# A change to a kernel

A Trainium2 kernel in raw Bass. Each change is traced through the code before it is run; then its result is given, and at the end why.

## The inputs

From the reference program:

~~~python
D_MODEL = 1024
BATCH = 1
SEQ = 512
DEPTH = 1
DEC_BATCH = 1
DEC_SEQ = 64
PAST_LEN = 128
CHUNK = 64
H_M = 4
HD_M = 128
D_M = H_M * HD_M
CONV_W = 4
H_FOX = 8
HD_FOX = 64
D_FOX = H_FOX * HD_FOX
FOX_BLOCK = 128
H_MEM = 4
HD_MEM = 128
D_MEM = H_MEM * HD_MEM
N_MEM = 256
N_BRANCH = 3
SPLIT_SIZES = (D_M, D_M, D_M, D_M, H_M, H_M, D_FOX, D_FOX, D_FOX, H_FOX, D_MEM, N_BRANCH * D_MODEL)
N_IN = 4 * D_M + 2 * H_M + 3 * D_FOX + H_FOX + D_MEM + N_BRANCH * D_MODEL
PEER_HEADS = 8
PEER_DQ = 256
N_KEYS = 128
N_EXPERTS = N_KEYS * N_KEYS
PEER_TOPK = 16
PEER_BLOCK = 256
EPS = 1e-6
kernel_name = 'hybrid_mlstm_fox_peer_stream'
~~~

The reference program's inputs, by name, type and shape:

~~~text
x_prompt: float32 [1, 512, 1024]
x_sample: float32 [1, 64, 1024]
mem_prompt: float32 [1, 256, 1024]
cache_fox_k: float32 [1, 1, 128, 8, 64]
cache_fox_v: float32 [1, 1, 128, 8, 64]
cache_fox_lf: float32 [1, 1, 128, 8]
state_mlstm_c: float32 [1, 1, 4, 128, 128]
state_mlstm_n: float32 [1, 1, 4, 128]
state_mlstm_m: float32 [1, 1, 4]
state_conv: float32 [1, 1, 3, 1024]
cache_mem_k: float32 [1, 1, 256, 4, 128]
cache_mem_v: float32 [1, 1, 256, 4, 128]
norm_mix: float32 [1, 1024]
w_in: float32 [1, 1024, 7184]
conv_w: float32 [1, 4, 1024]
conv_b: float32 [1, 1024]
b_m_i: float32 [1, 4]
b_m_f: float32 [1, 4]
norm_m_head: float32 [1, 512]
b_fox_f: float32 [1, 8]
norm_mem: float32 [1, 1024]
w_mem_kv: float32 [1, 1024, 1024]
w_up_m: float32 [1, 512, 1024]
w_up_f: float32 [1, 512, 1024]
w_up_c: float32 [1, 512, 1024]
w_out: float32 [1, 1024, 1024]
norm_ffn: float32 [1, 1024]
peer_wq: float32 [1, 1024, 2048]
peer_keys: float32 [1, 8, 2, 128, 128]
peer_u: float32 [1, 16384, 1024]
peer_v: float32 [1, 16384, 1024]
norm_final: float32 [1024]
~~~

## The kernel

This version passes the check below. Parts that the changes do not touch are left out, as marked.

~~~python
from contextlib import ExitStack
import concourse.bass as bass
from concourse import mybir
F32 = mybir.dt.float32
BF16 = mybir.dt.bfloat16
U32 = mybir.dt.uint32
ALU = mybir.AluOpType
ACT = mybir.ActivationFunctionType
AX = mybir.AxisListType
P = 128
D = 1024
KT = D // P
TP, TS = 512, 64
T = TP + TS
HALF = T // 2
NTT = 5
NMEM = 256
PAST = 128
HM, HF, HC = 4, 8, 4
# ... lines 20 to 22 left out
NPH = 8
NKEY = 128
TOPK = 16
NHC = NPH * 2
NCH = 128
GRP = 4
NG = NCH // GRP
# ... lines 30 to 39 left out
N_PROJ, N_GATE = 16, N_JP * 2 * NB
# ... lines 41 to 43 left out
U_PEER = U_WQ + NHC
U_V = U_PEER + NCH
RAW, RING = 4, 8
MQ, MK, FQ, FK, CQ, MO = 0, 4, 8, 12, 16, 20
FILL_SLOTS = [MO + k for k in range(4)] + [FQ + k for k in range(12)]
PRE_TILES = 4
FV_BANKS = {2: 0, 3: 1, 0: 4, 1: 5}
# ... lines 51 to 54 left out
LEAD = 6
GATE_SLOTS = 8
C_MIX, C_FFN, C_FIN, C_MEM, C_HEAD, C_CW, C_CB, C_ZB, C_IB = 0, 8, 16, 24, 32, 36, 68, 76, 77
N_PAR = 78
NSP = P
TD = T - NSP
NST = TOPK * NPH
NX = 16
TDX = TD - NX
XHALF = NX
N_XG = P // 2 // NX
RG = 6
NFT = 4
HP = P // 2
LH = NPH // 2
BODY = RING
# ... lines 71 to 81 stand in the diff
DVE_FIRST = 4
NBK = 6
LOADS_X = 100
X_DOT, X_GELU, X_COMB = 4, 64, 72
FIRST_W = {5: (0,), 6: (1,), 7: (2, 3)}
# ... lines 87 to 92 left out
def extras_before(c, first):
    return min(max((c - first + 1) // 2, 0), NX)
# ... lines 95 to 100 left out
def attention_items():
    items = [("fox", 2 * hp + hh, qi) for hp in range(HF // 2) for qi in range(NTT) for hh in range(2)]
    return items + [("mem", h, qi) for h in range(HC) for qi in range(NTT)]
# ... lines 104 to 111 left out
def out_index(i):
    nf = HF * NTT
    return i // 2 if i < nf else nf // 2 + i - nf
def norms_before(t):
# ... lines 116 to 119 left out
    h, first = (t - PRE_TILES) // 3, (t - PRE_TILES) % 3 == 0
    return max(h - 1, 0) if first else h
# ... lines 122 to 125 left out
def gate_pieces(i):
    n, first, total = (HF + HC) * NTT, 6 * N_PROJ + LEAD, 6 * N_GATE - LEAD
    return range(first + total * i // n, first + total * (i + 1) // n)
def gate_halves(i):
    return [p // 3 for p in gate_pieces(i) if p % 3 == 2]
def row_chunk(s):
# ... lines 132 to 142 left out
    during = N_STEP * DOTS_TWO // 2
    if d < during:
        return J_G * BODY + 2 + d * 2 * BODY // (DOTS_TWO * G_BODY)
# ... lines 146 to 150 left out
def program(nc, a, o):
    ctx = ExitStack()
    with ctx:
# ... lines 154 to 165 left out
        def sem(name):
            return ctx.enter_context(nc.semaphore(name))
        ps = ctx.enter_context(nc.psum_tensor("ps", [P, 8, 512], F32))
        xT = sb("xT", [P, KT, T], F32)
# ... lines 170 to 175 left out
        par = sb("par", [P, N_PAR], F32)
        ones = sb("ones", [P, P], F32)
        ident = sb("ident", [P, P], F32)
# ... lines 179 to 187 left out
        rx = sb("rx", [P, 2, NTT], F32)
        tails = sb("tails", [P, 2, KT, 3], F32)
        tot = sb("tot", [P, 2, NTT], F32)
        rT = sb("rT", [P, 2, NFT + 1], F32)
        ARENA = used[0]
# ... lines 193 to 201 left out
        mv = sb("mv", [P, NTT, 512], F32)
        fv = sb("fv", [P, NTT, 512], F32)
# ... lines 204 to 226 left out
        cS = sb("cS", [P, NTT, HM], F32)
# ... lines 228 to 245 left out
        GSB = P * TBLK * 4
# ... lines 247 to 276 left out
        hot1 = sb("hot1", [P, 2, GT // 2, P, 2], BF16)
        hot2 = sb("hot2", [P, 2, GT // 2, P, 2], BF16)
        hot_hi = sb("hot_hi", [P, 2, GT // 2, P, 2], BF16)
        hot_lo = sb("hot_lo", [P, 2, GT // 2, P, 2], BF16)
# ... lines 281 to 283 left out
        rowf = sb("rowf", [P, NST], F32)
        rowi = sb("rowi", [P, NST], U32)
        dots = place("dots", causal_at, [P, NST], F32)
        acts = place("acts", identb_at, [P, NST], F32)
        share = sb("share", [P, NST], F32)
        wsp = sb("wsp", [P, NST], F32)
        hb = sb("hb", [P, 2, TD], F32)
# ... lines 291 to 297 left out
        sel = sb("sel", [P, NX], F32)
        assert used[0] <= nc.sbuf_usable_end, used[0] - nc.sbuf_usable_end
        used[0] = LATE
        W_hi = sb("W_hi", [P, RING, TD], BF16)
        W_lo = sb("W_lo", [P, RING, TD], BF16)
        Gb = [sb("Gb0", [P, NBK, GRP, TBLK], F32)]
        Hb = [sb("Hb0", [P, GRP, TD], F32)]
        wb = sb("wb", [P, 2, TD], F32)
        assert used[0] <= HOT_END
        fin_y = place("fin_y", ARENA, [P, KT, T], F32)
        fin_sq = place("fin_sq", ARENA + GSB, [P, KT, T], F32)
        used[0] = ACT_HI
        Gb.append(sb("Gb1", [P, NBK, GRP, TBLK], F32))
        Hb.append(sb("Hb1", [P, GRP, TD], F32))
        accS = sb("accS", [P, D], F32)
        assert used[0] <= ACT_HI + 2 * KT * T * 2
        gd = nc.dram_tensor("gd", (NBK, P, NCH, TBLK), F32, kind="Internal").ap()
        hd = nc.dram_tensor("hd", (NG, P, GRP, TD), F32, kind="Internal").ap()
        gz = nc.dram_tensor("gz", (N_GATE, P, T), F32, kind="Internal").ap()
        raw_loaded = [sem(f"raw_loaded{i}") for i in range(RAW)]
        hi_ready, lo_ready, unit_used = sem("hi_ready"), sem("lo_ready"), sem("unit_used")
# ... lines 319 to 321 left out
        n_sq, n_add, n_ssq, n_rms, n_inv = sem("n_sq"), sem("n_add"), sem("n_ssq"), sem("n_rms"), sem("n_inv")
        n_scaled, n_hi, n_lo = sem("n_scaled"), sem("n_hi"), sem("n_lo")
# ... lines 324 to 349 left out
        v_ready, acc_done = sem("v_ready"), sem("acc_done")
        half_kept, tok_turned, rows_known = sem("half_kept"), sem("tok_turned"), sem("rows_known")
        rows_in = [sem(f"rows_in{i}") for i in range(RG)]
        dot_done, acts_done, wsp_done = sem("dot_done"), sem("acts_done"), sem("wsp_done")
        comb_done, sp_ready = sem("comb_done"), sem("sp_ready")
        r2_spread, r2_kept, xr_ready, h_scaled, h_hi, h_lo = (
            sem("r2_spread"), sem("r2_kept"), sem("xr_ready"), sem("h_scaled"), sem("h_hi"), sem("h_lo"))
        x_hi, x_lo, r0_spread, r0_kept = sem("x_hi"), sem("x_lo"), sem("r0_spread"), sem("r0_kept")
# ... lines 358 to 364 stand in the diff
        def _(sp):
            def load(src, slot, first, need):
                if not first:
                    sp.wait_ge(lo_ready, need)
                sp.dma_start(raw[:, slot, :], src).then_inc(raw_loaded[slot], 16)
            sp.dma_start(par[:, :], a["par"]).then_inc(par_in, 16)
            sp.wait_ge(x_in[2], 16)
            for n in range(2, RAW):
                load(a["units"][n], n, True, 0)
            sp.dma_start(mem_x[:, :, :], a["memT"]).then_inc(mem_in, 16)
            with sp.Fori(1, U_PEER // RAW) as i:
# ... lines 376 to 379 left out
            with sp.Fori(0, NCH // RAW) as i:
                for k in range(RAW):
                    load(a["u_units"][i * RAW + k], (U_PEER + k) % RAW, False, i * RAW + (U_PEER + k - RAW + 1))
            for k in range(GRP):
                load(a["v_units"][k], (U_V + k) % RAW, False, U_V + k - RAW + 1)
            def load_gh(g, pg, need):
                if need is not None:
                    sp.wait_ge(w_mul, need)
                sp.dma_start(Gb[pg][:, :, :, :].rearrange("e b c t -> e b (c t)"),
                             gd[:, :, bass.ds(g * GRP, GRP), :].rearrange("b e c t -> e b (c t)")).then_inc(gh_in[pg], 16)
                sp.dma_start(Hb[pg][:, :, :].rearrange("e c t -> e (c t)"),
                             hd[bass.ds(g, 1)].rearrange("o e c t -> (o e) (c t)")).then_inc(gh_in[pg], 16)
            def load_group(g, pg):
                load_gh(g, pg, (g - 1) * GRP)
                for k in range(GRP):
                    load(a["v_units"][g * GRP + k], (U_V + k) % RAW, False, g * GRP + (U_V + k - RAW + 1))
            for b in range(2):
                sp.wait_ge(b_written[b], NBK // 2 * PIECES * 16)
            sp.wait_ge(b_evac, N_STEP)
            for b in range(2):
                sp.wait_ge(h_written[b], 8 * (NCH - 2 * GRP))
            load_gh(0, 0, None)
            for k in range(GRP, 2 * GRP):
                load(a["v_units"][k], (U_V + k) % RAW, False, U_V + k - RAW + 1)
            sp.wait_ge(unit_used, U_V)
            load_gh(1, 1, None)
            with sp.Fori(0, (NG - 4) // 2) as i:
                for b in range(2):
                    load_group(i * 2 + 2 + b, b)
            for b in range(2):
# ... lines 410 to 419 stand in the diff
            pool.memset(ident[:, :], 0.0).then_inc(filled, 1)
            pool.memset(identb[:, :], 0.0).then_inc(filled, 1)
            pool.memset(causal[:, :], 1.0).then_inc(filled, 1)
            pool.memset(maskneg[:, :], 0.0).then_inc(filled, 1)
            pool.memset(epsb[:, :], EPS).then_inc(consts, 1)
# ... lines 425 to 429 left out
            for m in (ident, identb):
# ... lines 431 to 436 left out
            def low_half(n, k):
                pool.wait_ge(hi_ready, n + 1)
                pool.tensor_tensor(w_lo[:, k % RING, :], raw[:, k % RAW, :], w_hi[:, k % RING, :],
                                   ALU.subtract).then_inc(lo_ready, 1)
            def scaled_row(k):
                pool.wait_ge(r2_kept, 1)
                pool.tensor_tensor(proj[:, 8 + k, :], xT[:, k, :], wk[:, 1, :], ALU.mult).then_inc(xr_ready, 1)
            def scaled_low(k):
                pool.wait_ge(h_hi, k + 1)
                pool.wait_ge(h_scaled, k + 1)
                pool.tensor_tensor(act_lo[:, k, 0:TD], proj[:, 8 + k, 0:TD], act_hi[:, k, 0:TD], ALU.subtract).then_inc(h_lo, 1)
            pool.wait_ge(lo_ready, DVE_FIRST)
            pool.wait_ge(n_add, 2 * (KT - 1))
            for n in range(DVE_FIRST, RING):
                low_half(n, n)
            with pool.Fori(1, U_WQ // RING) as i:
# ... lines 453 to 461 left out
            def fetch(s, table, free=None, index=None):
                if free is not None:
                    pool.wait_ge(*free)
                pool.indirect_dma_start(out=rows[:, s % RG, :], out_offset=None, in_=table,
                                        in_offset=bass.IndirectOffsetOnAxis(ap=rowi[:, s:s + 1] if index is None else index, axis=0))\
# ... lines 467 to 473 stand in the diff
                        pool.wait_ge(rows_known, 1)
                    fetch(s, a["u_rows"], (dot_done, s - RG + 1) if s >= RG else None)
                if LOADS_X <= c < LOADS_X + 2 * N_XG:
                    half, g = divmod(c - LOADS_X, N_XG)
                    pool.wait_ge(x_known, 2)
                    at, to = half * HP + HP - NX, half * HP + g * NX
                    pool.dma_start(xin[to:to + NX, :, :], xpair[at:at + NX, :, g * NX:(g + 1) * NX]).then_inc(x_moved, 16)
            def fetch_v(n, table, index):
                fetch(NST + n, table, (comb_done, n - RG + 1) if n >= RG else (dot_done, NST + n - RG + 1), index)
            for c in range(NCH):
                fetch_v(n_main(c), v_rows, rowi[:, c:c + 1])
                i = (c - X_DOT) // 2
                if c == X_DOT + 2 * i and 0 <= i < NX:
                    if i == 0:
                        pool.wait_ge(rowx_known, 1)
                    fetch_v(n_dot(i), a["u_rows"], rowx[:, i:i + 1])
# ... lines 490 to 495 stand in the diff
                rows = slice(i * KT // 4, (i + 1) * KT // 4)
                act.dma_start(xT[:, rows, :], a["xT"][:, rows, :]).then_inc(x_in[i], 16)
                if i == 0:
                    act.dma_start(raw[:, 0, :], a["units"][0]).then_inc(raw_loaded[0], 16)
            act.dma_start(raw[:, 1, :], a["units"][1]).then_inc(raw_loaded[1], 16)
            def load_small():
# ... lines 502 to 506 left out
                act.dma_start(m0b[:, :], a["m0"].broadcast_to((P, HM))).then_inc(small_in, 16)
# ... lines 508 to 511 left out
            def square(x, sq, ready=None, tiles=range(KT)):
                for k in tiles:
                    if ready:
                        act.wait_ge(*ready(k))
                    act.activation(sq[:, k, :], x[:, k, :], ACT.Square).then_inc(n_sq, 1)
# ... lines 517 to 520 left out
            def high(i, h, hi):
                for k in range(KT):
                    act.wait_ge(n_scaled, KT * i + k + 1)
                    act.activation(hi[:, k, :], h[:, k, :], ACT.Copy).then_inc(n_hi, 1)
            def high_half(n, k, load_count=None):
                act.wait_ge(raw_loaded[k % RAW], load_count)
                act.activation(w_hi[:, k % RING, :], raw[:, k % RAW, :], ACT.Copy).then_inc(hi_ready, 1)
# ... lines 528 to 534 left out
            for k in range(KT):
                act.wait_ge(x_in[k // (KT // 4)], 16)
                act.activation(raw_hi[:, k, :], xT[:, k, :], ACT.Copy, scale=par[:, C_MIX + k:C_MIX + k + 1]).then_inc(x_hi, 1)
                if k == 1:
                    high_unit(0)
            for n in range(1, 4):
                high_unit(n)
                square(xT, mix_sq, None, range((0, 0, 3, 6)[n], (0, 3, 6, 8)[n]))
# ... lines 543 to 546 left out
            root(0, rx[:, 0, :], ps[:, 6, 0:NTT])
# ... lines 548 to 550 left out
            act.activation(wk[:, 1, :], ps[:, 6:8, :].rearrange("p a b -> p (a b)")[:, 0:T], ACT.Copy).then_inc(r0_kept, 1)
# ... lines 552 to 567 left out
            for q in range(N_MEMK):
                act.wait_ge(unit_used, U_MEMK + q + 1)
                act.activation(mkT[:, q, :], ps[:, 2 + q % 2, 0:NMEM], ACT.Copy).then_inc(memk_evac, 1)
# ... lines 571 to 577 left out
            act.activation(mvN[:, :, :], ps[:, 4:6, :], ACT.Copy).then_inc(nat_evac, 1)
# ... lines 579 to 588 left out
            for first, buf, convs in ((U_MV, mv, (3, 4)), (U_FV, fv, (5, 6, 7))):
                if buf is fv:
                    gate_rows()
                for k in range(4):
                    high_unit(first + k + RING)
                    if k < len(convs):
                        silu(convs[k])
                for t in (2, 3, 0, 1):
                    bank = 4 + t if buf is mv else FV_BANKS[t]
                    act.activation(buf[:, t, :], ps[:, bank, :], ACT.Copy).then_inc(nat_evac, 1)
                act.activation(buf[0:TS, 4, :], ps[0:TS, 2 if buf is mv else 3, :], ACT.Copy).then_inc(nat_evac, 1)
# ... lines 600 to 603 left out
            def fill_out(x):
# ... lines 605 to 619 left out
                act.activation(dst, ps[:, 6 + half, 0:HALF], ACT.Copy).then_inc(fill_evac, 1)
# ... lines 621 to 644 left out
            def head_high(h):
                act.wait_ge(nb_dve, N_NB * h + 4)
                act.activation(proj_b[:, MO + h, 0, :], proj[:, MK + h, :], ACT.Copy).then_inc(nb_hi, 1)
# ... lines 648 to 689 left out
            def copy_turned(i):
# ... lines 691 to 696 left out
                if qi < 4:
                    act.activation(dst[:, 0:nb * P], ps[:, 2 + i % 2, 0:nb * P], ACT.Copy).then_inc(a_pt, 1)
                elif kind == "mem":
                    act.activation(dst.rearrange("p (b t) -> p b t", b=4)[:, 0:2, 0:TS],
                                   ps[:, 2 + i % 2, :].rearrange("p (b t) -> p b t", b=4)[:, 0:2, 0:TS],
                                   ACT.Copy).then_inc(a_pt, 1)
                else:
                    act.activation(dst[:, 0:TS], ps[:, 2 + i % 2, 0:TS], ACT.Copy)
                    act.activation(dst[0:TS, P:P + TS], ps[0:TS, 2 + i % 2, P:P + TS], ACT.Copy).then_inc(a_pt, 1)
            def out_high(i):
# ... lines 707 to 713 left out
                act.activation(proj_b[:, slot, 0, qi * P:qi * P + n], ps[:, 4 + out_index(i) % 2, 0:n],
                               ACT.Copy).then_inc(a_oh, 1)
# ... lines 716 to 721 left out
            for i in range(len(items)):
# ... lines 723 to 738 left out
                if i == HF * NTT + 6:
                    act.wait_ge(early_out, 5 * 16)
                    act.wait_ge(a_pv, HF * NTT)
# ... lines 742 to 752 left out
            def merged_high(j):
                act.wait_ge(g_acc, merged_count(j))
                act.activation(mg_hi[:, j, :], proj[:, acc_slot(j), :], ACT.Copy).then_inc(g_mhi, 1)
# ... lines 756 to 772 left out
            def out_high(k):
                act.wait_ge(x2_ready, k + 1)
                act.activation(xg_hi[:, k, :], xT[:, k, :], ACT.Copy, scale=par[:, C_FFN + k:C_FFN + k + 1]).then_inc(n_hi, 1)
                square(xT, proj[:, 0:KT, :], None, [k])
# ... lines 777 to 783 left out
            def keep_half(q):
                at = slice(q // (NHC // 2) * HP, (q // (NHC // 2) + 1) * HP)
                act.wait_ge(s_ready, q + 1)
                act.activation(S3[at, q % (NHC // 2), :], ps[at, 5 + 2 * (q % 2), 0:NKEY], ACT.Copy).then_inc(half_kept, 1)
            for q in range(NHC):
# ... lines 789 to 792 left out
                act.activation(qr[:, q % 2, :].rearrange("p (a b) -> p a b", a=2),
                               ps[:, 2 * (q % 2):2 * (q % 2) + 2, 0:HALF], ACT.Copy).then_inc(q_evac, 1)
                if q == 1:
                    act.wait_ge(r2_spread, 1)
                    act.activation(wk[:, 1, :], ps[:, 6:8, :].rearrange("p a b -> p (a b)")[:, 0:T], ACT.Copy).then_inc(r2_kept, 1)
                high_unit(n + RING)
                k = q - 3
                if 0 <= k < KT:
                    act.wait_ge(xr_ready, k + 1)
                    g = par[:, C_FFN + k:C_FFN + k + 1]
                    act.activation(act_hi[:, k, 0:TD], proj[:, 8 + k, 0:TD], ACT.Copy, scale=g).then_inc(h_hi, 1)
                    act.wait_ge(h_hi, k + 1)
                    act.activation(proj[:, 8 + k, :], proj[:, 8 + k, :], ACT.Copy, scale=g).then_inc(h_scaled, 1)
            for q in range(NHC - 2, NHC):
                keep_half(q)
            def chunk(j, k, first=False):
                act.wait_ge(unit_used, j * BODY + (U_PEER + k + 1))
                if not (first and k < 2):
                    act.wait_ge(h_written[k % 2], j * (16 * BODY // 2) + 16 * (k // 2))
                act.activation(hb[:, k % 2, 0:TDX], ps[:, k % 2, 0:TDX], ACT.Gelu_apprx_tanh).then_inc(gelu_done, 1)
# ... lines 813 to 816 left out
            def write_piece(blk, b, piece, evacuated):
                rows = slice(piece * (NCH // PIECES), (piece + 1) * (NCH // PIECES))
# ... lines 819 to 821 left out
            def two_bodies(it, first=False, last=False):
                for b in range(2):
                    for k in range(BODY):
                        chunk(it * 2 + (J_G + b), k)
                        if first and b == 0 and k == 1:
# ... lines 827 to 833 stand in the diff
                                           ps[:, 2 + 2 * (s % 2):4 + 2 * (s % 2), :].rearrange("p a (u k) -> p (a u) k", k=P),
                                           ACT.Copy).then_inc(b_evac, 1)
                        if b == 1 and not last:
                            write_piece(it * 2, 0, k, it * (2 * G_BODY) + G_BODY)
                        if b == 0 and not first:
                            write_piece(it * 2 - 1, 1, k, it * (2 * G_BODY))
            act.wait_ge(h_scaled, KT)
            act.activation(x_rep[:, :].rearrange("p (x q t) -> p x q t", x=KT, t=NX),
                           proj[:, 8:8 + KT, TDX:TD].unsqueeze(2).broadcast_to((P, KT, P // NX, NX)), ACT.Copy).then_inc(x_kept, 1)
            act.activation(hb[:, :, TDX:TD], ident[:, 0:2 * NX].rearrange("p (a b) -> p a b", a=2), ACT.Copy)
            for k in range(BODY):
                chunk(0, k, first=True)
            act.wait_ge(x_turned, 1)
            act.activation(x_rep[:, :], ps[:, 2:4, :].rearrange("p a b -> p (a b)"), ACT.Copy).then_inc(x_kept, 1)
            with act.Fori(1, J_G - 1) as j:
# ... lines 849 to 857 left out
            two_bodies(0, first=True)
            with act.Fori(1, NBK // 2) as it:
                two_bodies(it)
            two_bodies(NBK // 2, last=True)
            def w_high(c, slot):
                act.wait_ge(w_mul, c + 1)
                act.activation(W_hi[:, slot, :], wb[:, slot % 2, :], ACT.Copy).then_inc(w_hi_done, 1)
            for k in range(BODY):
                chunk(J_END, k)
            for k in range(BODY):
                chunk(J_END + 1, k)
                if k == 3:
                    act.wait_ge(dot_done, NST)
# ... lines 871 to 875 left out
            def v_body(i):
                for k in range(RING):
                    act.wait_ge(unit_used, i * RING + (U_V - RING + k + 1))
                    high_half(None, U_V + k, i * (16 * RING // RAW) + 16 * ((U_V + k) // RAW + 1))
                    w_high(i * RING + (k - 2), (k - 2) % RING)
            with act.Fori(1, X_GELU // RING) as i:
                v_body(i)
            act.wait_ge(comb_done, n_dot(NX - 1) + 1)
            act.activation(xtab[:, 1, :], xtab[:, 0, :], ACT.Gelu_apprx_tanh).then_inc(x_acts, 1)
            with act.Fori(X_GELU // RING, NCH // RING) as i:
                v_body(i)
            for c in range(NCH - 2, NCH):
# ... lines 888 to 893 stand in the diff
                dve.wait_ge(n_rms, i + 1)
                dve.reciprocal(rs, rs).then_inc(n_inv, 1)
                dve.wait_ge(n_inv, i + 1)
                scaled(i, x, col, rs, h, hi, lo)
            def scaled(i, x, col, rs, h, hi, lo, beside=lambda k: None):
                for k in range(KT + 1):
                    beside(k)
                    if k < KT:
                        dve.scalar_tensor_tensor(out=h[:, k, :], in0=x[:, k, :], scalar=par[:, col + k:col + k + 1],
                                                 in1=rs, op0=ALU.mult, op1=ALU.mult).then_inc(n_scaled, 1)
# ... lines 904 to 906 left out
            def add_square(i, k, sq):
                dve.wait_ge(n_sq, KT * i + k + 1)
                if k > 1:
                    dve.wait_ge(n_add, (KT - 1) * i + k - 1)
                dve.tensor_tensor(sq[:, 0, :], sq[:, 0, :], sq[:, k, :], ALU.add).then_inc(n_add, 1)
            def first_low(n):
                dve.wait_ge(hi_ready, n + 1)
                dve.tensor_tensor(w_lo[:, n, :], raw[:, n, :], w_hi[:, n, :], ALU.subtract).then_inc(lo_ready, 1)
            dve.wait_ge(par_in, 16)
            for k in range(KT):
                dve.wait_ge(x_hi, k + 1)
                dve.scalar_tensor_tensor(out=raw_lo[:, k, :], in0=xT[:, k, :], scalar=par[:, C_MIX + k:C_MIX + k + 1],
# ... lines 919 to 937 left out
            scaled(0, xT, C_MIX, ps[:, 6:8, :].rearrange("p a b -> p (a b)")[:, 0:T], mix_h, act_hi, act_lo,
# ... lines 939 to 957 left out
            for c in range(KT):
                y = wk[:, 3 + c % 2, :]
                w = [par[:, C_CW + 8 * j + c:C_CW + 8 * j + c + 1] for j in range(4)]
                if c >= 2:
                    dve.wait_ge(conv_done, c - 1)
                dve.tensor_scalar(y, proj[:, c, :], w[3], par[:, C_CB + c:C_CB + c + 1], ALU.mult,
                                  ALU.add).then_inc(conv_step, 1)
                step += 1
                for j in range(1, 4):
# ... lines 967 to 969 left out
                    last = dve.scalar_tensor_tensor(out=y[:, TP:T], in0=xs[:, c, 3 - j:3 - j + TS], scalar=w[3 - j],
# ... lines 971 to 973 left out
                if c == 0:
                    dve.wait_ge(unit_used, U_SMALL + 1)
                    row(dve.tensor_scalar(two(zrow[:, :]), ps[0:40, 0:2, 0:HALF], par[0:40, C_ZB:C_ZB + 1], None,
                                          ALU.add), False)
                    row(dve.tensor_scalar(two(c_row[:, :]), ps[64:68, 0:2, 0:HALF], par[64:68, C_IB:C_IB + 1], None,
# ... lines 979 to 982 left out
            for lo_, hi_ in ((0, TP), (TP, T)):
                row(dve.tensor_tensor_scan(m_row[:, lo_:hi_], ones[0:4, 0:1].broadcast_to((4, hi_ - lo_)),
# ... lines 985 to 992 left out
            row(dve.tensor_tensor_scan(cum[32:40, 0:TP], ones[32:40, 0:1].broadcast_to((8, TP)), lsig[32:40, 0:TP],
                                       0.0, ALU.mult, ALU.add), False)
            row(dve.tensor_tensor_scan(wk[32:40, 2, 0:192], ones[32:40, 0:1].broadcast_to((8, 192)),
# ... lines 996 to 1023 left out
            def head_scale(h):
                out = proj[:, MK + h, :]
                dve.wait_ge(nb_dve, N_NB * h + 2)
                dve.scalar_tensor_tensor(out=out, in0=out, scalar=par[:, C_HEAD + h:C_HEAD + h + 1],
# ... lines 1028 to 1036 left out
            def split_cum(part):
# ... lines 1038 to 1047 left out
                if part < 2:
                    step(dve.tensor_tensor(rest, rest, work, ALU.subtract))
                    row_ = (96, 64)[part]
# ... lines 1051 to 1244 left out
            dve.tensor_copy(iota2[:, :, :], iota[:, :].unsqueeze(2).broadcast_to((P, P, 2)))
            def pairs_of(i, n, vals, idx, topf_, abf_, eq_):
# ... lines 1247 to 1249 left out
                firsts = lists[:, :, 0, :].unsqueeze(3).broadcast_to((P, n, TOPK, TOPK))
                seconds = lists[:, :, 1, :].unsqueeze(2).broadcast_to((P, n, TOPK, TOPK))
                places = abf_[:, :, :, :].rearrange("p c k h -> p c (k h)").unsqueeze(2).broadcast_to((P, 2, TOPK, size))
                ramp = iota16[:, :, 0:size].unsqueeze(1).broadcast_to((P, 2, TOPK, size))
                keys_ = topf_[:, :, :, :].rearrange("p c a h -> p (c a) h").unsqueeze(2).broadcast_to((P, 2 * TOPK, TOPK, n))
# ... lines 1255 to 1266 left out
                step2(dve.tensor_tensor(trip[:, 2, out].rearrange("p (k h) -> p h k", h=n), best[:, 0:n, :],
                                        best[:, 0:n, 0:1].broadcast_to((P, n, TOPK)), ALU.subtract))
# ... lines 1269 to 1277 left out
            dve.scalar_tensor_tensor(out=rowf[:, :], in0=trip[:, 0, 0:NST], scalar=float(NKEY), in1=trip[:, 1, 0:NST],
# ... lines 1279 to 1303 left out
            for sums3, w3 in shares:
                for i in range(w3.shape[1]):
                    ins = dve.tensor_tensor(w3[:, i, :, :], w3[:, i, :, :],
                                            sums3[:, 1, i, :].unsqueeze(2).broadcast_to(w3[:, i, :, :].shape), ALU.mult)
            ins.then_inc(soft, 1)
            dve.wait_ge(soft, 4)
            dve.tensor_copy(share[:, :], trip[:, 2, 0:NST])
# ... lines 1311 to 1313 left out
            dve.tensor_reduce(sel[:, :], ident[:, :].rearrange("p (q t) -> p t q", t=NX), AX.X, ALU.add).then_inc(x_sel, 1)
            for x in range(DOTS_WAIT):
                dot(NFT * DOTS_EARLY + x)
            for c in range(2):
                dve.wait_ge(tk_turned, c + 1)
                dve.tensor_copy(pair[:, c, 0:TD], ps[:, 2 + c, 0:TD])
            dve.wait_ge(tk_turned, 3)
            dve.tensor_copy(pair[:, 2, 0:TD], ps[:, 4, 0:TD]).then_inc(soft, 1)
            dve.wait_ge(soft, 5)
            dve.tensor_tensor(pair[:, 3, 0:TD], ps[:, 4, 0:TD], pair[:, 2, 0:TD], ALU.subtract).then_inc(paired, 1)
            dve.wait_ge(paired, 1)
            lanes = iota2[:, :, :].unsqueeze(1).broadcast_to((P, GT // 2, P, 2))
            def one_hots(s):
                c = s % 2
                def of(row):
                    cols = pair[:, row, s * GT:(s + 1) * GT]
                    return cols.rearrange("p (g u) -> p g u", u=2).unsqueeze(2).broadcast_to((P, GT // 2, P, 2))
# ... lines 1331 to 1336 left out
                dve.tensor_tensor(hot_lo[:, c, :, :, :], hot1[:, c, :, :, :], of(3), ALU.mult).then_inc(b_hot, 1)
            done = NFT * DOTS_EARLY + DOTS_WAIT
            for i in range(N_STEP):
                one_hots(i)
                for s in range(done + i * DOTS_TWO // 2, done + (i + 1) * DOTS_TWO // 2):
# ... lines 1342 to 1355 stand in the diff
            dve.wait_ge(acts_done, 1)
            dve.tensor_tensor(wsp[:, :], acts[:, :], share[:, :], ALU.mult).then_inc(wsp_done, 1)
            dve.wait_ge(wsp_done, 1)
            def row_of(n):
                if n:
                    dve.wait_ge(comb_done, n)
                at = (NST + n) % RG
                dve.wait_ge(rows_in[at], 16 * ((NST + n) // RG + 1))
                return rows[:, at, :]
            def combine(s):
# ... lines 1366 to 1369 left out
                else:
                    dve.wait_ge(unit_used, U_V)
# ... lines 1372 to 1393 left out
            for c in range(NCH):
                g, k = c // GRP, c % GRP
                if k == 0:
                    dve.wait_ge(gh_in[g % 2], 32 * (g // 2 + 1))
                if c >= 2:
                    dve.wait_ge(w_lo_done, c - 1)
                if c == 0:
                    dve.wait_ge(b_evac, N_STEP)
# ... lines 1402 to 1408 stand in the diff
                combine(c)
                i = (c - X_DOT) // 2
                if c == X_DOT + 2 * i and 0 <= i < NX:
                    x_dot(i)
                i = (c - X_COMB) // 2
                if c == X_COMB + 2 * i and 0 <= i < NX:
                    x_combine(i)
            w_low(NCH - 1)
            for d in range(KT):
                dve.wait_ge(v_ready, d + 1)
                dve.tensor_tensor(xT[:, d, 0:TDX], ps[:, d, 0:TDX], xT[:, d, 0:TDX], ALU.add).then_inc(acc_done, 1)
                if d == 3:
                    dve.wait_ge(sp_ready, 1)
                    dve.tensor_tensor(xT[:, :, TDX:TD], ps[:, 2, 0:KT * NX].rearrange("p (a b) -> p a b", a=KT),
                                      xT[:, :, TDX:TD], ALU.add).then_inc(acc_done, 1)
                    for x in range(2):
                        dve.tensor_tensor(xT[:, 4 * x:4 * x + 4, TD:T], ps[:, x, :].rearrange("p (a b) -> p a b", a=4),
                                          xT[:, 4 * x:4 * x + 4, TD:T], ALU.add).then_inc(acc_done, 1)
                for k in FIN_ADDS.get(d, ()):
                    add_square(3, k, fin_sq)
# ... lines 1429 to 1435 stand in the diff
        @block.tensor
        def _(pe):
            def sums(i, sq, out, n):
                pe.wait_ge(n_add, (KT - 1) * (i + 1))
                for half in range(len(out)):
                    last = pe.matmul(out[half], ones[:, :], sq[:, 0, half * n:(half + 1) * n], start=True, stop=True)
                last.then_inc(n_ssq, 1)
            def tile(slot, rhs_hi, rhs_lo, bank, kts=KT, width=P, c0_=0, n=HALF, halves=2, ready=None, split=n_lo, beside=()):
                for k in range(kts):
                    for at, do in beside:
                        if at == k:
# ... lines 1447 to 1450 left out
                    for w, x in ((w_hi, rhs_hi), (w_hi, rhs_lo), (w_lo, rhs_hi)):
                        for half in range(halves):
                            last = pe.matmul(ps[:, bank + half, 0:n], w[:, slot, col:col + P],
# ... lines 1454 to 1457 left out
            def natural(first, u, hi, lo, frames, banks, freed=None):
                n = first + u
                pe.wait_ge(lo_ready, n + 1)
                for i, ((f0, nf), bank) in enumerate(zip(frames, banks)):
                    if freed and u == 0 and freed[i]:
                        pe.wait_ge(nat_evac, freed[i])
                    for k2 in range(2):
                        k = 2 * u + k2
                        for x, w in ((hi, w_hi), (lo, w_hi), (hi, w_lo)):
                            last = pe.matmul(ps[0:nf, bank, :], x[:, k, f0:f0 + nf],
# ... lines 1468 to 1475 left out
            def x_sums():
                pe.wait_ge(n_add, KT - 1)
                for t, t0 in enumerate(spots):
                    last = pe.matmul(ps[:, 6, t:t + 1], mix_sq[:, 0, t0:t0 + P], ones[:, 0:1], start=True, stop=True)
                last.then_inc(n_ssq, 1)
            def x_rows():
                pe.wait_ge(n_inv, 1)
                pe.wait_ge(n_rms, 2)
                for t in range(4):
                    pe.matmul(row0[:, t * P:(t + 1) * P], rx[:, 1, t:t + 1].broadcast_to((P, P)), ident[:, :], start=True,
                              stop=True)
                pe.matmul(row0[:, TP:T], rx[TS:P, 1, 4:5].broadcast_to((P - TS, P)), ident[TS:P, TS:P], start=True,
# ... lines 1488 to 1490 left out
            def first_tile():
# ... lines 1492 to 1498 left out
                pe.wait_ge(lo_ready, 1)
# ... lines 1500 to 1505 left out
            for k in range(1, N_T):
                pe.wait_ge(lo_ready, U_T + k + 1)
# ... lines 1508 to 1512 left out
            pe.wait_ge(lo_ready, U_SMALL + 1)
# ... lines 1514 to 1517 left out
            for q in range(N_MEMK):
                pe.wait_ge(lo_ready, U_MEMK + q + 1)
# ... lines 1520 to 1532 left out
            def fill(p):
                f, part = p // 3, p % 3
                n, half = U_FILL + f // 2, f % 2
                if part == 0:
                    pe.wait_ge(lo_ready, n + 1)
# ... lines 1538 to 1548 left out
            def turn_rows():
                pe.wait_ge(row_dve, 8)
                pe.wait_ge(nat_evac, 6)
                for t in range(NTT):
                    n = P if t < 4 else TS
                    last = pe.transpose(ps[0:n, 2, 4 * t:4 * t + 4], c_row[:, t * P:t * P + n], ident[0:4, 0:4])
# ... lines 1555 to 1559 left out
            def head_sums(h):
                pe.wait_ge(nb_sq, h + 1)
                for half in range(2):
                    pe.wait_ge(fill_evac, norm_index(h) + half - 1)
                    pe.matmul(ps[:, 6 + half, 0:HALF], ones[:, :], wk[:, 4, half * HALF:(half + 1) * HALF],
# ... lines 1565 to 1571 left out
            for h in range(HM):
# ... lines 1573 to 1597 left out
                for j in range(5):
                    pe.wait_ge(m_sw, 5 * h + j + 1)
                    if j < 4:
                        sw = wk[:, j % 2, 0:TP - P * j]
                        pe.matmul(ps[:, 4, P * j:TP], mv[:, j, P * h:P * (h + 1)], sw, start=(j == 0), stop=(j == 3))
                        pe.matmul(ps[:, 5, P * j:TP], ones[:, :], sw, start=(j == 0), stop=(j == 3)).then_inc(m_acc, 1)
# ... lines 1604 to 1619 left out
                pe.transpose(ps[0:TS, 2, 0:P], kT[:, TP:T], ident[:, :]).then_inc(m_kt, 1)
# ... lines 1621 to 1630 left out
                pe.matmul(ps[:, 2, 384:385], wk[0:TS, 1, 0:P], ones[0:TS, 0:1], start=True, stop=True).then_inc(m_st, 1)
# ... lines 1632 to 1654 left out
            def att_values(i):
# ... lines 1656 to 1661 left out
                for b, (s0, ns) in enumerate(blocks):
                    last = pe.transpose(ps[0:ns, 2 + i % 2, b * P:b * P + n], wk[0:n, i % 2, s0:s0 + ns], ident[0:n, 0:n])
# ... lines 1664 to 1703 left out
            pe.wait_ge(a_ol, HF * NTT // 2 + HC * NTT)
            pe.wait_ge(fill_evac, 2 * (N_PROJ + N_GATE + HM))
            pe.wait_ge(nb_dve, N_NB * HM)
            for u in range(N_JP * NB):
                n, s0 = U_MERGE + u, branch_slot[u % NB]
                pe.wait_ge(lo_ready, n + 1)
# ... lines 1710 to 1717 left out
            for j in range(KT):
                n = U_OUT + j
                pe.wait_ge(lo_ready, n + 1)
# ... lines 1721 to 1724 left out
            def key_scores(q):
# ... lines 1726 to 1729 left out
                for t in range(NFT):
                    c0_ = (t - 1) * P if t else TD
                    pe.matmul(ps[:, 4 + 2 * (q % 2), t * P:(t + 1) * P], qr[:, q % 2, c0_:c0_ + P], keys[:, q, :],
                              start=True, stop=True)
                at = slice(q // (NHC // 2) * HP, (q // (NHC // 2) + 1) * HP)
                last = pe.matmul(ps[at, 5 + 2 * (q % 2), 0:NKEY], qr[:, q % 2, TD - HP:TD], keys[:, q, :], start=True, stop=True)
                last.then_inc(s_ready, 1)
            def token_sums():
                pe.wait_ge(n_add, (KT - 1) * 3)
                sq = proj[:, 0, :]
                for t in range(NFT):
                    c0_ = (t - 1) * P if t else TD
                    pe.matmul(ps[:, 6, t:t + 1], sq[:, c0_:c0_ + P], ones[:, 0:1], start=True, stop=True)
                for b in range(2):
                    last = pe.matmul(ps[b * HP:(b + 1) * HP, 6, NFT:NFT + 1], sq[:, TD - HP:TD], ones[:, 0:1], start=True, stop=True)
                last.then_inc(n_ssq, 1)
            def token_rows():
                pe.wait_ge(n_inv, 3)
                for t in range(1, NFT):
                    pe.matmul(ps[:, 6, (t - 1) * P:t * P], rT[:, 1, t:t + 1].broadcast_to((P, P)), ident[:, :], start=True, stop=True)
                pe.matmul(ps[:, 6, TD - HP:TD], rT[0:HP, 1, NFT:NFT + 1].broadcast_to((HP, P)), ident[0:HP, 0:HP], start=True, stop=True)
                pe.matmul(ps[:, 6, TD:TP], rT[:, 1, 0:1].broadcast_to((P, P)), ident[:, 0:TP - TD], start=True, stop=True)
                pe.matmul(ps[:, 7, 0:TS], rT[:, 1, 0:1].broadcast_to((P, P)), ident[:, TP - TD:P], start=True,
# ... lines 1753 to 1755 left out
            for q in range(NHC):
                n = U_WQ + q
                pe.wait_ge(lo_ready, n + 1)
# ... lines 1759 to 1773 left out
            def chunk(j, k, first=False):
                pe.wait_ge(lo_ready, j * BODY + (U_PEER + k + 1))
                if not (first and k < 2):
                    pe.wait_ge(gelu_done, j * BODY + (k - 1))
                tile((U_PEER + k) % RING, a_hi, a_lo, k % 2, n=TDX, halves=1).then_inc(unit_used, 1)
            def g_step(it, b, k, first=False):
                s = b * G_BODY + k - 1
                e = s % 2
                pe.wait_ge(b_hot, it * (2 * G_BODY) + (s + 1))
                if not (first and s < 2):
                    pe.wait_ge(b_evac, it * (2 * G_BODY) + (s - 1))
                for u in range(GT):
                    out = ps[:, 2 + 2 * e + u // 4, u % 4 * P:(u % 4 + 1) * P]
                    turned = hot2[:, e, u // 2, :, u % 2]
# ... lines 1788 to 1798 stand in the diff
            pe.wait_ge(tk1, 4 * NHC)
            pe.wait_ge(h_scaled, KT)
            for x in range(KT):
                last = pe.transpose(ps[:, 6 + x // 4, x % 4 * P:(x % 4 + 1) * P], proj[:, 8 + x, TD:T], ident[:, :])
            last.then_inc(tok_turned, 1)
            pe.wait_ge(x_kept, 1)
            for x in range(KT):
                last = pe.transpose(ps[:, 2 + x // 4, x % 4 * P:(x % 4 + 1) * P], x_rep[:, x * P:(x + 1) * P], ident[:, :])
            last.then_inc(x_turned, 1)
            with pe.Fori(1, J_G) as j:
# ... lines 1809 to 1811 left out
            pe.wait_ge(x_kept, 2)
            for c in range(3):
                for t in range(NFT - 1):
                    pe.transpose(ps[:, 2 + c, t * P:(t + 1) * P], trip[:, c, (t + 1) * P:(t + 2) * P], ident[:, :])
                for x in range(2):
                    at = slice(x * HP, (x + 1) * HP)
# ... lines 1818 to 1825 stand in the diff
            pe.wait_ge(b_evac, N_STEP)
            pe.wait_ge(dot_done, NST)
            pe.wait_ge(gelu_done, NCH)
            def peer_v(c, k, first=False):
                pe.wait_ge(lo_ready, c + (U_V + 1))
                pe.wait_ge(w_lo_done, c + 1)
                slot = (U_V + k) % RING
                for d in range(KT):
                    for w, x in ((w_hi, W_hi), (w_hi, W_lo), (w_lo, W_hi)):
                        ins = pe.matmul(ps[:, d, 0:TDX], w[:, slot, d * P:(d + 1) * P], x[:, k, 0:TDX],
                                        start=(first and w is w_hi and x is W_hi), stop=False)
                ins.then_inc(unit_used, 1)
            for k in range(RING):
                peer_v(k, k, first=(k == 0))
            with pe.Fori(1, NCH // RING - 1) as i:
                for k in range(RING):
                    peer_v(i * RING + k, k)
            for k in range(RING - V_LAST):
                peer_v(NCH - RING + k, k)
            pe.wait_ge(lo_ready, U_V + NCH)
            pe.wait_ge(w_lo_done, NCH)
            for d in range(KT):
                for k in range(RING - V_LAST, RING):
                    slot = (U_V + k) % RING
                    for w, x in ((w_hi, W_hi), (w_hi, W_lo), (w_lo, W_hi)):
                        ins = pe.matmul(ps[:, d, 0:TDX], w[:, slot, d * P:(d + 1) * P], x[:, k, 0:TDX], start=False,
                                        stop=(k == RING - 1 and w is w_lo))
                ins.then_inc(v_ready, 1)
                if d == 3:
                    pe.wait_ge(comb_done, NST + 2 * NX)
                    pe.wait_ge(x_sel, 1)
                    pe.wait_ge(acc_done, 3)
                    for e in range(KT):
                        pe.matmul(ps[:, 2, e * NX:(e + 1) * NX], accX[:, e * P:(e + 1) * P], sel[:, :], start=True, stop=True)
                    for e in range(KT):
# ... lines 1861 to 1870 stand in the diff
            pe.wait_ge(n_inv, 4)
            for t in range(4):
                pe.matmul(row_[:, t * P:(t + 1) * P], tot[:, 1, t:t + 1].broadcast_to((P, P)), ident[:, :], start=True, stop=True)
            pe.matmul(row_[:, TP:T], tot[TS:P, 1, 4:5].broadcast_to((P - TS, P)), ident[TS:P, TS:P], start=True,
                      stop=True).then_inc(r_spread, 1)
_OUTS = {
    "y": (P, KT, T), "fk": (P, 4, T), "fv_p": (P, 4, 512), "fv_s": (TS, 512), "lf_p": (8, TP), "lf_s": (8, TS),
    "cn_p": (P, HM, P + 1), "m_p": (HM, 1), "conv_p": (P, KT, 3), "memk": (P, HC, NMEM),
    "memv": (P, 2, 512), "cn_s": (P, HM, P + 1), "m_s": (HM, 1), "conv_s": (P, KT, 3),
}
def kernel(**x):
    import numpy as np
    import concourse.bacc as bacc
# ... lines 1884 to 1912 left out
    par = np.zeros((P, N_PAR), f32)
    for col, name in ((C_MIX, "norm_mix"), (C_FFN, "norm_ffn"), (C_FIN, "norm_final"), (C_MEM, "norm_mem")):
        par[:, col:col + KT] = channels(x[name].reshape(-1))
    par[:, C_HEAD:C_HEAD + HM] = channels(x["norm_m_head"][0])
    par[:, C_CW:C_CW + 32] = x["conv_w"][0].reshape(4, KT, P).transpose(2, 0, 1).reshape(P, 32)
    par[:, C_CB:C_CB + KT] = channels(x["conv_b"][0])
    par[0:HM, C_ZB], par[32:32 + HF, C_ZB], par[64:64 + HM, C_IB] = x["b_m_f"][0], x["b_fox_f"][0], x["b_m_i"][0]
    ins = {
        "units": units,
        "u_units": x["peer_u"][0].reshape(NCH, P, KT, P).transpose(0, 3, 2, 1).reshape(NCH, P, 1024),
        "v_units": x["peer_v"][0].reshape(NCH, P, D),
        "u_rows": x["peer_u"][0],
        "par": par,
        "xT": channels(np.concatenate([x["x_prompt"][0], x["x_sample"][0]]).T),
# ... lines 1927 to 1964 left out
~~~

## The check

Each version is built for the chip and then run in the instruction-level simulator with its race detector on. The run must end, and the outputs must be finite and agree with the reference within bounds. A version can fail by a data race, a semaphore race, a deadlock, NaN or inf, wrong values, a read of memory that it has not written, or a refusal by the build. The simulator fills memory that was never written with NaN and refuses most reads of bytes that still belong to an earlier tile.

## Change 1, to the kernel above

~~~diff
--- before.py
+++ after.py
@@ -71,11 +71,14 @@
 J_G = 6
 GT = 8
 V_LAST = 4
-FIN_ADDS = {4: (1,), 5: (2, 3), 6: (4, 5), 7: (6, 7)}
+FIN_ADDS = {4: (1,), 5: (2, 3), 6: (4, 5)}
+FIN_POOL = 2
 G_BODY = 7
 TBLK = GT * G_BODY
 NBLK = TD // TBLK
-N_STEP = TD // GT
+G_LAST = G_BODY - NX // GT
+N_STEP = TDX // GT
+N_VLOW = 4
 J_END = J_G + NBLK
 PIECES = 8
 N_TK = 16
@@ -358,7 +361,8 @@
         x_turned, x_kept, x_known, x_moved, rowx_known = (sem("x_turned"), sem("x_kept"), sem("x_known"), sem("x_moved"),
                                                           sem("rowx_known"))
         x_acts, x_sel, x_wsp = sem("x_acts"), sem("x_sel"), sem("x_wsp")
-        y_out, r_spread = sem("y_out"), sem("r_spread")
+        y_out, r_spread, p_gain, p_scaled, row_kept = (
+            sem("y_out"), sem("r_spread"), sem("p_gain"), sem("p_scaled"), sem("row_kept"))
         items = attention_items()
         block = ctx.enter_context(nc.Block())
         @block.sync
@@ -410,10 +414,15 @@
                 sp.wait_ge(h_written[b], 8 * NCH)
             for g in range(NG - 2, NG):
                 load_group(g, g % 2)
-            for k in range(0, KT, 2):
-                sp.wait_ge(n_scaled, 2 * KT + k + 2)
-                sp.dma_start(o["y"][:, k:k + 2, :], fin_y[:, k:k + 2, :]).then_inc(y_out, 16)
-            sp.wait_ge(y_out, KT // 2 * 16)
+            for k in range(KT - FIN_POOL):
+                sp.wait_ge(n_scaled, 2 * KT + k + 1)
+                sp.dma_start(o["y"][:, k:k + 1, :], fin_y[:, k:k + 1, :]).then_inc(y_out, 16)
+                if k in (2, 4):
+                    i = k // 2 - 1
+                    at = KT - FIN_POOL + i
+                    sp.wait_ge(p_scaled, i + 1)
+                    sp.dma_start(o["y"][:, at:at + 1, :], fin_y[:, at:at + 1, :]).then_inc(y_out, 16)
+            sp.wait_ge(y_out, KT * 16)
         @block.gpsimd
         def _(pool):
             pool.memset(ones[:, :], 1.0).then_inc(consts, 1)
@@ -467,7 +476,7 @@
                     .then_inc(rows_in[s % RG], 16)
             v_rows = a["v_units"].rearrange("c e d -> (c e) d")
             for c in range(NCH):
-                if c + RING < NCH:
+                if c + RING < NCH + N_VLOW:
                     low_half(U_PEER + RING + c, U_PEER + RING + c)
                 for s in [s for s in range(NST) if row_chunk(s) == c]:
                     if s == 0:
@@ -490,6 +499,13 @@
                 i = (c - X_COMB) // 2
                 if c == X_COMB + 2 * i and 0 <= i < NX:
                     fetch_v(n_comb(i), v_rows, rowx[:, i:i + 1])
+            for k in range(KT - FIN_POOL, KT):
+                pool.wait_ge(acc_done, 4 + k)
+                pool.tensor_scalar(fin_y[:, k, :], xT[:, k, :], par[:, C_FIN + k:C_FIN + k + 1], None, ALU.mult).then_inc(p_gain, 1)
+            pool.wait_ge(p_gain, FIN_POOL)
+            pool.wait_ge(row_kept, 1)
+            for k in range(KT - FIN_POOL, KT):
+                pool.tensor_tensor(fin_y[:, k, :], fin_y[:, k, :], fin_sq[:, 1, :], ALU.mult).then_inc(p_scaled, 1)
         @block.scalar
         def _(act):
             for i in range(4):
@@ -827,7 +843,7 @@
                             act.wait_ge(paired, 1)
                         if k == 1 and not first:
                             act.wait_ge(b_written[b], it * (PIECES * 16))
-                        if k:
+                        if k and not (last and b == 1 and k > G_LAST):
                             s, at = b * G_BODY + k - 1, (k - 1) * GT
                             act.wait_ge(b_prod, it * (2 * G_BODY) + (s + 1))
                             act.activation(gsb[:, b, :, at:at + GT].rearrange("p k u -> p u k"),
@@ -888,6 +904,8 @@
                 w_high(c, c % RING)
             square(xT, fin_sq, lambda k: (acc_done, 6 if k < 4 else k + 4))
             root(3, tot[:, 0, :], ps[:, 0:NTT, 0:1].rearrange("p a b -> p (a b)"))
+            act.wait_ge(r_spread, 1)
+            act.activation(fin_sq[:, 1, :], ps[:, 5:7, :].rearrange("p a b -> p (a b)")[:, 0:T], ACT.Copy).then_inc(row_kept, 1)
         @block.vector
         def _(dve):
             def norm(i, x, col, rs, h, hi, lo):
@@ -1342,14 +1360,12 @@
                     dot(s)
             def unit_low(c):
                 dve.wait_ge(hi_ready, U_V + c + 1)
-                if c == 0:
-                    dve.wait_ge(lo_ready, U_V)
+                if c == N_VLOW:
+                    dve.wait_ge(lo_ready, U_V + N_VLOW)
                 dve.tensor_tensor(w_lo[:, (U_V + c) % RING, :], raw[:, (U_V + c) % RAW, :], w_hi[:, (U_V + c) % RING, :],
                                   ALU.subtract).then_inc(lo_ready, 1)
             for s in range(done + N_STEP * DOTS_TWO // 2, NST):
                 dot(s)
-                if s in (NST - 6, NST - 3):
-                    unit_low((s - (NST - 6)) // 3)
             dve.wait_ge(b_prod, N_STEP)
             dve.wait_ge(x_moved, 2 * N_XG * 16)
             dve.tensor_copy(rowx[:, :], xin[:, 0, :]).then_inc(rowx_known, 1)
@@ -1402,7 +1418,7 @@
                 out, h = (t.rearrange("p (b t) -> p b t", b=NBLK) for t in (wb[:, c % 2, :], Hb[g % 2][:, k, :]))
                 dve.tensor_tensor(out[:, 0:NBK, :], h[:, 0:NBK, :], Gb[g % 2][:, :, k, :], ALU.mult)
                 dve.tensor_tensor(out[:, NBK:NBLK, :], h[:, NBK:NBLK, :], gsb[:, :, c, :], ALU.mult).then_inc(w_mul, 1)
-                if c + 2 < NCH:
+                if N_VLOW <= c + 2 < NCH:
                     unit_low(c + 2)
                 if c:
                     w_low(c - 1)
@@ -1429,7 +1445,7 @@
             dve.wait_ge(n_rms, 4)
             dve.reciprocal(tot[:, 1, :], tot[:, 0, :]).then_inc(n_inv, 1)
             dve.wait_ge(r_spread, 1)
-            for k in range(KT):
+            for k in range(KT - FIN_POOL):
                 dve.scalar_tensor_tensor(out=fin_y[:, k, :], in0=xT[:, k, :], scalar=par[:, C_FIN + k:C_FIN + k + 1],
                                          in1=ps[:, 5:7, :].rearrange("p a b -> p (a b)")[:, 0:T],
                                          op0=ALU.mult, op1=ALU.mult).then_inc(n_scaled, 1)
@@ -1788,11 +1804,11 @@
                     pe.matmul(out, turned, hot_hi[:, e, u // 2, :, u % 2], start=True, stop=False)
                     last = pe.matmul(out, turned, hot_lo[:, e, u // 2, :, u % 2], start=False, stop=True)
                 last.then_inc(b_prod, 1)
-            def two_bodies(it, first=False):
+            def two_bodies(it, first=False, last=False):
                 for b in range(2):
                     for k in range(BODY):
                         chunk(it * 2 + (J_G + b), k)
-                        if k:
+                        if k and not (last and b == 1 and k > G_LAST):
                             g_step(it, b, k, first)
             for k in range(BODY):
                 chunk(0, k, first=True)
@@ -1818,8 +1834,9 @@
                     last = pe.matmul(ps[at, 2 + c, TD - HP:TD], trip[at, c, NFT * P:T], ident[at, at], start=True, stop=True)
                 last.then_inc(tk_turned, 1)
             two_bodies(0, first=True)
-            with pe.Fori(1, NBLK // 2) as it:
+            with pe.Fori(1, NBLK // 2 - 1) as it:
                 two_bodies(it)
+            two_bodies(NBLK // 2 - 1, last=True)
             with pe.Fori(J_END, NCH // BODY) as j:
                 for k in range(BODY):
                     chunk(j, k)
@@ -1861,10 +1878,13 @@
                         ins = pe.transpose(ps[:, e // 4, e % 4 * P:(e % 4 + 1) * P], accS[:, e * P:(e + 1) * P], ident[:, :])
                     ins.then_inc(sp_ready, 1)
             pe.wait_ge(acc_done, 8)
-            pe.wait_ge(n_add, (KT - 1) * 4)
-            for t in range(NTT):
-                t0 = min(t * P, T - P)
-                last = pe.matmul(ps[:, t, 0:1], fin_sq[:, 0, t0:t0 + P], ones[:, 0:1], start=True, stop=True)
+            pe.wait_ge(n_add, (KT - 1) * 3 + KT - 3)
+            for k in (0, KT - 2, KT - 1):
+                if k:
+                    pe.wait_ge(n_sq, KT * 3 + k + 1)
+                for t in range(NTT):
+                    t0 = min(t * P, T - P)
+                    last = pe.matmul(ps[:, t, 0:1], fin_sq[:, k, t0:t0 + P], ones[:, 0:1], start=(k == 0), stop=(k == KT - 1))
             last.then_inc(n_ssq, 1)
             row_ = ps[:, 5:7, :].rearrange("p a b -> p (a b)")
             pe.wait_ge(acc_done, 10)
~~~

### Trace

1. The hunks in order.
 - Constants: FIN_ADDS loses k=6,7; FIN_POOL=2; G_LAST=7-16//8=5; N_STEP=TDX//GT=432//8=54 (was 56); N_VLOW=4.
 - Semaphores p_gain, p_scaled, row_kept are added.
 - Sync: `y` leaves in eight one-tile DMAs, tiles 6 and 7 gated by p_scaled.
 - Pool: low_half runs four units further; a tail forms fin_y tiles 6 and 7.
 - Scalar: the last body skips evacuations for k>5; the spread row in banks 5 and 6 is copied to fin_sq[:,1,:].
 - Vector: unit_low starts at V unit 4; the final scaling covers six tiles.
 - Tensor: g_step is skipped for k>5 in the last body, which is peeled; the sum of squares accumulates three tiles in banks 0 to 4.

2. G step counts. TD=448, TBLK=56, NBLK=8. Tensor runs two_bodies(0), Fori(1, 3), then two_bodies(3, last=True). Three full pairs give 3*14=42 steps; the last gives 7+5=12, so b_prod reaches 54. Scalar's final call is two_bodies(NBK // 2 = 3, last=True) with the same guard. Its last wait is 3*14+12=54, and b_evac ends at 54. Vector's `for i in range(N_STEP)` makes 54 one-hots. The waits for the final counts of b_prod and b_evac in sync, tensor and vector all use N_STEP. The counts agree.

3. Are unwritten G columns read? Block 7 covers tokens 392 to 447. Five steps write columns 0 to 39, which end at 432=TDX. Vector still reads `gsb[:, :, c, :]`, columns 40 to 55 of b=1 included. Block 5 used the same b=1 buffer with all seven steps, so those bytes are written, finite and stale. They reach wb columns 432:448, then W_hi/W_lo. The peer_v matmuls read `x[:, k, 0:TDX]` only, so they never enter a result. The last odd block is not sent to gd, which has NBK=6 blocks; block 5's transfers read bytes that are not overwritten in columns 40 to 55. Neither NaN nor wrong values follow.

4. The dot schedule. `during = N_STEP * DOTS_TWO // 2` shrinks, moving some dots to the tail loop `range(done + N_STEP * DOTS_TWO // 2, NST)`; both sites use the same constant. The mapping of tail dots to chunks is in left-out lines, so only the consistency of the two expressions can be stated. The fetch and dot ring of RG=6 keeps its waits.

5. Pool's longer low_half. The condition `c + RING < NCH + N_VLOW` holds up to c=123, giving units U_PEER+8 to U_PEER+131=U_V+3. Can this lock with scalar's `if k == 3: act.wait_ge(dot_done, NST)`? That wait follows chunk(J_END+1, 3), which is chunk 120+3=123. The unit eight ahead of it is U_V+3; the lines in chunk that form the high half are left out, but v_body starting at V8 requires chunks 120 to 127 to form V0 to V7. Thus V3's high half precedes the wait, and pool passes c=123 with no need of V4. Pool can then issue any fetch at c=124 to 127. The margin is exactly zero units, yet it closes.

6. Raw and w_lo slots. Sync loads V4 to V7 once lo_ready reaches U_V+1 to U_V+4; those are now pool increments. w_lo slot (U_V+k)%8 is protected through hi_ready, since the high half takes the slot the earlier unit freed. Pool has no new dependence on vector's V work there.

7. lo_ready with two incrementing engines. Vector's first unit_low is at c=2 for unit 4, and `if c == N_VLOW` waits for U_V+4 before incrementing. All pool increments are then past. Units 4 to 127 follow for c=2 to 125. The final count is U_V+128, as `pe.wait_ge(lo_ready, U_V + NCH)` wants. At c=6, unit 8 needs the high half of V8, which needs unit_used for V0; that needs w_low(0), issued at c=1. No cycle.

8. Final squares. Vector adds k=1 to 5: n_add = 21+5 = 26, equal to (KT-1)*3+KT-3. Tensor then adds fin_sq tiles 0, 6, 7, the latter after n_sq 31 and 32. All eight squares are counted once. start=True occurs at k=0 in each of banks 0 to 4, stop at k=7; one group per bank, so the clear described in the Trainium skill's "PSUM — Partial Sum Buffer" hits no other open group. acc_done 8 covers vector's reads of bank 4, and 7 the late reads of banks 0 and 1. Vector's d=7 add touches bank 7 only.

9. Pool tail. acc_done is 4 after d=3, then 5, 6, 7; d=6 gives 10 and d=7 gives 11. `acc_done, 4 + k` gives 10 and 11, so both tiles of xT are final. par is ordered through vector's par_in wait. Operands are SBUF, legal for pool. The bytes of fin_y are old gsb, last read by vector before these adds. p_gain>=2 separates the in-place multiply.

10. fin_sq[:,1,:] is overwritten by scalar after r_spread. Vector read tile 1 at n_add 22, and tensor waited for 26 before the chain n_ssq, root, n_inv, r_spread. Tensor reads tiles 0, 6, 7 only. row_kept orders pool's read.

11. Scalar and vector both wait for r_spread and then read banks 5 and 6. Is this a bank conflict? Nothing orders the two reads. The Trainium skill's PSUM page counts reads by two engines in one bank and quadrant as a collision on the chip. Two reads do not race over data, and whether the simulator flags them is not shown. The mix norm has a similar pair: scalar copies ps[:, 6:8] for r0_kept, and vector's scaled(0) takes ps[:, 6:8]; the ordering lines there are left out. This remains the open risk.

12. Output. Tiles 0 to 5 wait for n_scaled 17 to 22, which vector's six instructions reach. At k=2 tile 6 waits for p_scaled 1; at k=4 tile 7 waits for 2. Eight DMAs give 128=KT*16. Pool's tail depends on nothing that sync holds up.

13. Weighing. All counts close, the stale G columns are never consumed, and the pool and scalar order leaves no cycle. The riskiest new access is scalar's row copy beside vector's reads of banks 5 and 6; being a pair of reads behind `act.wait_ge(r_spread, 1)` and its vector twin, it has no data hazard, though a strict bank check could report it. The forecast is a pass, with a bank conflict as the main alternative.

Verdict before the run: it passes the check (chance of passing: 75 in 100).

### Result

The version failed with a data race.

~~~text
PsumBankConflict: PSUM bank conflict (core 0): Activation READ(ps) and the earlier DVE READ(ps) both use PSUM bank 5, partitions 0-31, and nothing orders them: the earlier instruction is DVE instruction #2556 and engine Activation is only synchronized with DVE instructions through #2550.
Prior Instruction I-9226 : DVE TensorScalarPtr out=[dt.float32@fin_y_165_set+2880:[[4608, 128], [1, 576]]] in=[dt.float32@xT_49_set+2880:[[4608, 128], [1, 576]], dt.float32@par_55_set+21:[[78, 128], [1, 1]], dt.float32@ps_set+2560:[[4096, 128], [1, 576]]] op0=AluOpType.mult reverse0=False op1=AluOpType.mult reverse1=False apply_transpose=False is_tensor_scalar_addr=False is_scalar_tensor_tensor=True is_tensor_tensor_scan=False negate_second_output=False  update:S[n_scaled]++1
Current Instruction I-4921 : ACT Activation wait:S[r_spread]>=1 out=[dt.float32@fin_sq_166_set+576:[[4608, 128], [1, 576]]] in=[dt.float32@ps_set+2560:[[4096, 128], [1, 576]], 0, 1, 0] func=ActivationFunctionType.Copy  update:S[row_kept]++1
~~~

## Trying a fix

Step 11 found this pair. The earlier DVE read, `#2556`, is the `k = 5` scaling: `fin_y` offset 2880 is 5*576. Activation's `row_kept` copy is ordered only through `#2550`, six instructions earlier. Its wait on `r_spread` leaves all six scaling reads of bank 5 unordered.

~~~diff
--- before.py
+++ after.py
@@ -1446,4 +1446,5 @@
             dve.reciprocal(tot[:, 1, :], tot[:, 0, :]).then_inc(n_inv, 1)
             dve.wait_ge(r_spread, 1)
+            dve.wait_ge(row_kept, 1)
             for k in range(KT - FIN_POOL):
                 dve.scalar_tensor_tensor(out=fin_y[:, k, :], in0=xT[:, k, :], scalar=par[:, C_FIN + k:C_FIN + k + 1],
~~~

Vector's six PSUM reads now follow completion of Scalar's row copy, so banks 5 and 6 have one reader at a time. Scalar's copy needs `n_inv` and `r_spread`, both produced before Vector's new wait, so no cycle arises. `row_kept` reaches 1 and both Vector and Pool wait only for that count. The remaining risk is a fault in the Pool tail or the output DMAs that the first error hid; their counts and tile ranges close on a recount. Chance of passing: 92 in 100.

The patched version passed the check.

The run confirms that the `row_kept` wait removes the reported conflict and that no later fault fails the check; the patched version was not run on a chip. The patch cures the fault and keeps the whole change. It gives up the overlap of Scalar's row copy with Vector's six scalings. The `r_spread` wait kept before it is now implied. Scalar could instead wait for `n_scaled` 22, which would hold back Pool's last multiplies.

## Why change 1 failed

The rule that decides the case is in the Trainium skill's "PSUM — Partial Sum Buffer": two engines on one bank and quadrant at the same time collide, reads against reads included. A shared wait on `r_spread` orders each reader after Tensor's write, but not the readers among themselves. Before the change vector alone read the spread row, so that one wait was enough.

A chip would be harmed where the reads overlap: the page reports error 1004 and wrong data for colliding readers.

The trace in hindsight. Step 11 found the exact pair, then let it go: "Two reads do not race over data, and whether the simulator flags them is not shown." Step 13 repeats it as "no data hazard". The PSUM page that step 11 itself cites says colliding reads return wrong data, and step 13 itself names a bank conflict as the main alternative. Both waits on `r_spread` and both `ps[:, 5:7, :]` operands are printed, and no wait joins the two engines after them, so the conflict could be read from the code before the run.

The comparison with the mix norm carried no weight: the order there was never established, and the change adds its own pair.

The counts of steps 2, 7, 8 and 12 hold, and the patched version leaves them as they are.

To carry over. When a change gives a second engine an access to a PSUM bank and 32-partition quadrant that another engine also accesses, look for an order between the two accesses; different banks or different quadrants need none. Read against read counts as a conflict, whichever addresses the two touch, and a wait that both engines share does not order them against each other.
